# A change to a kernel

A Trainium2 kernel in raw Bass. Each change is traced through the code before it is run; then its result is given, and at the end why.

## The inputs

From the reference program:

~~~python
D_MODEL = 1024
BATCH = 1
SEQ = 512
DEPTH = 2
D_FF = 2816
MLA_HEADS = 4
MLA_NOPE_DIM = 64
MLA_ROPE_DIM = 32
MLA_V_DIM = 64
MLA_Q_LORA = 256
MLA_KV_LORA = 128
DIFF_HEADS = 4
DIFF_QK_DIM = 32
DIFF_V_DIM = 64
NSA_HEADS = 8
NSA_GROUPS = 2
NSA_DK = 64
NSA_DV = 64
CMP_BLOCK = 32
CMP_STRIDE = 16
CMP_HIDDEN = 256
SEL_BLOCK = 64
SEL_TOPK = 16
WINDOW = 512
NSA_Q_BLOCK = 64
ATTN_Q_BLOCK = 128
ROPE_THETA = 10000.0
EPS = 1e-6
NEG = -1e30
FORCE = 1e4
D_MIX = MLA_HEADS * MLA_V_DIM + DIFF_HEADS * DIFF_V_DIM + NSA_HEADS * NSA_DV
IN_SPLITS = (
    MLA_Q_LORA,
    MLA_KV_LORA,
    MLA_ROPE_DIM,
    DIFF_HEADS * 2 * DIFF_QK_DIM,
    DIFF_HEADS * 2 * DIFF_QK_DIM,
    DIFF_HEADS * DIFF_V_DIM,
    NSA_HEADS * NSA_DK,
    3 * 2 * NSA_GROUPS * NSA_DK,
    NSA_HEADS * 3,
)
N_IN = sum(IN_SPLITS)
DEPTH_2 = 1
GRID_W = 64
CTX_LEN = 256
RET_HEADS = 4
RET_DK = 128
RET_DV = 128
RET_CHUNK = 128
GLA_HEADS = 4
GLA_DK = 64
GLA_DV = 128
GLA_RANK = 16
GLA_TAU = 16.0
def setup_inputs(seed=0):
    out = dict(first_inputs(seed))
    for name, value in second_inputs(seed + 1).items():
        if name != "x":
            out[name + "_2"] = value
    return out
def setup_inputs(seed=0):
    import zlib
    import numpy as np
    out = dict(_drawn_inputs(seed))
    spreads = {}
    factors = {'ffn_norm_g': 3.142,
     'mix_norm_g': 2.919,
     'mla_q_norm_g': 8.0,
     'mla_kv_norm_g': 8.0,
     'diff_norm_g': 5.53,
     'nsa_cmp_pos': 8.0,
     'nsa_cmp_b1': 8.0,
     'nsa_gate_b': 8.0,
     'norm1_w_2': 6.953,
     'norm2_w_2': 2.717,
     'ret_norm_w_2': 8.0,
     'gla_norm_w_2': 7.958,
     'norm3_w_2': 7.591}
    for name, (base, spread) in spreads.items():
        noise = np.random.default_rng([zlib.crc32(name.encode()), seed]).standard_normal(out[name].shape)
        drawn = base * np.exp(spread * noise) if base else spread * noise
        out[name] = jnp.asarray(drawn.astype(out[name].dtype))
    for name, factor in factors.items():
        out[name] = (out[name] * factor).astype(out[name].dtype)
    return out
~~~

## The kernel

This version passes the check below. Parts that the changes do not touch are left out, as marked.

~~~python
from contextlib import ExitStack
import numpy as np
import concourse.bass as bass
from concourse import mybir
F32 = mybir.dt.float32
F32R = mybir.dt.float32r
BF16 = mybir.dt.bfloat16
ALU = mybir.AluOpType
ACT = mybir.ActivationFunctionType
AX_X = mybir.AxisListType.X
P = 128
D = 1024
KD = D // P
T = 512
TT = T // P
C = 256
TC = T + C
DEPTH = 2
D_FF = 2816
NF = D_FF // P
EPS = 1e-6
SLOTS = 4
SLOT = KD * P
PARTS = ((0, 8), (8, 8), (16, 6))
FFN_SLOTS = 2 * NF + KD * len(PARTS)
MLA_H, MLA_NOPE, MLA_ROPE = 4, 64, 32
MLA_QK = MLA_NOPE + MLA_ROPE
MLA_QR, MLA_KVR = 256, 128
DIFF_H, DIFF_QK = 4, 32
NSA_H, NSA_G = 8, 2
DV = 64
# ... lines 32 to 40 left out
TILES = ([("cq", IN_CQ, 0), ("cq", IN_CQ + P, 1), ("cq", IN_CKV, 2), ("kr", IN_KR, 0), ("ck", CMP_K, 0), ("cv", CMP_V, 0)]
# ... lines 42 to 45 left out
N_T, N_R = len(TILES), KD // ROW_K
# ... lines 47 to 54 left out
MIX_SLOTS = PROJ_SLOTS + ADA_SLOTS + KD
# ... lines 56 to 63 left out
HEADS = ([("mla", h, 0) for h in range(MLA_H)] + [("diff", h, m) for h in range(DIFF_H) for m in range(2)]
         + [("slc", h, 0) for h in range(NSA_H)] + [("win", h, 0) for h in range(NSA_H)])
NH = len(HEADS)
# ... lines 67 to 73 left out
MIX_Y = KD
RET_H, RET_DK = 4, 128
GLA_H, GLA_DK, GLA_RANK, GLA_TAU = 4, 64, 16, 16.0
# ... lines 77 to 81 left out
IN_2.update(rk_ctx=IN_2["rk"], gk_ctx=IN_2["gk"])
# ... lines 83 to 90 left out
OUTS_2 = []
# ... lines 92 to 106 left out
S_FFN1 = 0
S_MIX2 = S_FFN1 + FFN_SLOTS
S_FFN2 = S_MIX2 + len(SLOTS_2) + KD
SLOTS_ALL = DEPTH * LAYER_SLOTS + S_FFN2 + FFN_SLOTS
assert S_MIX2 % SLOTS == 0 and S_FFN2 % SLOTS == 0
Y_FFN1 = KD
Y_MIX2 = Y_FFN1 + len(PARTS) * KD
Y_FFN2 = Y_MIX2 + KD
# ... lines 115 to 122 left out
NORMS = 3
class Signal:
    def __init__(self, sem, per_layer, start=0):
        self.sem, self.per_layer, self.start = sem, per_layer, start
    def __call__(self, layer, n):
        return self.sem, layer * self.per_layer + (self.start + n)
def build(nc, a, out):
    ctx = ExitStack()
    with ctx:
        top = [(nc.sbuf_base + 63) // 64 * 64]
        def put(name, shape, dt=F32):
            t = nc.alloc_sbuf_tensor_at(name, shape, dt, offset=top[0])
            size = int(np.prod(shape[1:])) * (2 if dt == BF16 else 4)
            top[0] += (size + 31) // 32 * 32
            assert top[0] <= nc.sbuf_usable_end, (name, top[0])
            return t
        def sem(name):
            return ctx.enter_context(nc.semaphore(name))
        def signal(name, per_layer, start=0):
            return Signal(sem(name), per_layer, start)
        x_lat = put("x_lat", [P, KD, T])
# ... lines 144 to 147 left out
        h_hi = put("h_hi", [P, KD, T], F32R)
        h_lo = put("h_lo", [P, KD, T], F32R)
        squares_at = top[0]
        squares = put("squares", [P, 2, TC])
        normed_at = top[0]
        normed = put("normed", [P, 2, TC])
        rstd = put("rstd", [P, TC])
        ident = put("ident", [P, P])
# ... lines 156 to 161 stand in the diff
        rotate = put("rotate", [P, 2, P])
        ident_b = put("ident_b", [P, P], BF16)
# ... lines 164 to 174 left out
        zone = top[0]
        a_hi = put("a_hi", [P, PARTS[0][1], TC], F32R)
        a_lo = put("a_lo", [P, PARTS[0][1], TC], F32R)
        silu_g = put("silu_g", [P, 2, TC])
        gated = put("gated", [P, 2, TC])
# ... lines 180 to 185 stand in the diff
        gain_rows_2 = put("gain_rows_2", [P, P])
        cond = put("cond", [P, KD, 2])
        causal = put("causal", [P, P])
        top[0] = zone
        y_rows = put("y_rows", [P, 2, D])
        top[0] = zone
# ... lines 192 to 229 left out
        top[0] = zone + 4 * (2 * MLA_H * T + TT * MLA_H * DV + 2 * 2 * T + TT * 2 * P + 4 * T + 2 * T + 2 * TT * P)
# ... lines 231 to 233 left out
        top[0] = latents_at
# ... lines 235 to 239 left out
        top[0] = rope_at
# ... lines 241 to 244 left out
        log_steps = put("log_steps", [P, 4, 2 * RET_H])
# ... lines 246 to 251 left out
        top[0] = zone
# ... lines 253 to 294 left out
        psum = ctx.enter_context(nc.psum_tensor("psum", [P, 8, 512], F32))
# ... lines 296 to 304 left out
        lo_ready = sem("lo_ready")
        slot_used = sem("slot_used")
        sq_ready = signal("sq_ready", NORMS * KD)
        sq_used = signal("sq_used", NORMS * (KD - 1), 1)
# ... lines 309 to 317 stand in the diff
        a_lo_ready = signal("a_lo_ready", 2 * NF, 2)
        LAYER_Y = 2 * len(PARTS) * KD + MIX_Y
        x_updated = signal("x_updated", LAYER_Y, KD)
# ... lines 321 to 372 left out
        o_turned = signal("o_turned", 2 * TT)
        o_hi_ready = signal("o_hi_ready", 2 * TT)
# ... lines 375 to 381 stand in the diff
        block2_loaded = sem("block2_loaded")
        ctx_loaded = sem("ctx_loaded")
# ... lines 384 to 444 left out
        FFN_S0 = (0, FFN_SLOTS + MIX_SLOTS)
        FFN_Y0 = (0, len(PARTS) * KD + MIX_Y)
        FFN_N0 = (0, NF)
        LAST = DEPTH
        def slot_of(layer, s):
            return layer * (LAYER_SLOTS // SLOTS) + s // SLOTS, s % SLOTS
        LAT = [(0, 0, T)]
        BOTH = [(0, 0, T), (T, 0, C)]
        def units():
            return [(n, n // PAIRS, n % PAIRS) for n in range(UNITS)]
        MIX_S0, MIX_Y0 = FFN_SLOTS, len(PARTS) * KD
# ... lines 456 to 463 left out
        def halves(hi, lo):
            return (lambda k: hi[:, k, :]), (lambda k: lo[:, k, :])
# ... lines 466 to 508 left out
            def gate_and_up(turn, f, gate, up):
                for i in range(SLOTS):
                    load_slot(turn, i, slot_tile(i), (gate, up)[i % 2][:, :, bass.ds(f + i // 2 * P, P)])
            def ffn(layer, s, gate, up, down, done=0):
                for f0, nf in PARTS:
                    turn, _ = slot_of(layer, s)
                    with sp.Fori(done if f0 == 0 else 0, nf // 2) as it:
                        gate_and_up(turn + it, it * (2 * P) + f0 * P, gate, up)
                    s += 2 * nf
                    turn, _ = slot_of(layer, s)
                    with sp.Fori(0, KD // SLOTS) as it:
                        for i in range(SLOTS):
                            load_slot(turn + it, i, slot_tile(i, nf),
                                      down[:, f0:f0 + nf, bass.ds(it * (SLOTS * P) + i * P, P)])
                    s += KD
# ... lines 524 to 636 left out
        def _(pool):
            for i in range(SLOTS):
                nc.gpsimd.memset(w_raw[:, i, :], 0.0).then_inc(lo_ready, 1)
            with pool.Fori(0, SLOTS_ALL // SLOTS) as turn:
                for i in range(SLOTS):
                    pool.wait_ge(hi_ready, turn * SLOTS + (i + 1))
                    nc.gpsimd.tensor_tensor(w_lo[:, i, :], w_raw[:, i, :], w_hi[:, i, :].bitcast(F32),
                                            ALU.subtract).then_inc(lo_ready, 1)
        @block.scalar
        def _(act):
            def split(turn, pos):
                act.wait_ge(slot_loaded[pos], turn * 16 + 16)
                act.wait_ge(slot_used, turn * SLOTS + (pos + 1))
                nc.scalar.activation(w_hi[:, pos, :], w_raw[:, pos, :], ACT.Copy).then_inc(hi_ready, 1)
            def square(layer, v, y, c, groups):
                act.wait_ge(*x_updated(layer, y - KD + c + 1))
                act.wait_ge(*sq_used(layer, v * (KD - 1) + (0 if c < 2 else max(1, c - 2))))
# ... lines 654 to 665 stand in the diff
                nc.scalar.activation(squares[:, 0, 0:groups[-1][1] + groups[-1][2]], rstd[:, 0:groups[-1][1] + groups[-1][2]], ACT.Square,
# ... lines 667 to 673 stand in the diff
                        else:
                            last = nc.scalar.activation(hi[:, c, :], normed[:, c % 2, o:o + n], ACT.Identity, bias=shift(c, g))
                    last.then_inc(h_hi_ready.sem, 1)
            def ffn(layer, s, f, groups, then, last_ffn=False):
                width = groups[-1][0] + groups[-1][2]
                for part, (f0, nf) in enumerate(PARTS):
                    turn, _ = slot_of(layer, s + SLOTS)
                    with act.Fori(0, nf // 2) as it:
                        for i in range(2):
                            split(turn + it, 2 * i)
                            split(turn + it, 2 * i + 1)
                            tile = it * 2 + (f + f0 + i)
                            act.wait_ge(slot_used, (turn + it) * SLOTS + (2 * i + 2))
                            for g, (o, _, n) in enumerate(groups):
                                last = nc.scalar.activation(silu_g[:, i, o:o + n], psum[:, 3 * i + 2 * g, 0:n], ACT.Silu)
                            last.then_inc(silu_done.sem, 1)
                            act.wait_ge(*gated_ready(layer, tile + 1))
                            nc.scalar.activation(a_hi[:, bass.ds(it * 2 + i, 1), 0:width], gated[:, i:i + 1, 0:width],
                                                 ACT.Copy).then_inc(a_hi_ready.sem, 1)
                    s += 2 * nf
                    turn, _ = slot_of(layer, s + SLOTS)
                    if part < len(PARTS) - 1:
                        with act.Fori(0, KD // SLOTS) as it:
                            for i in range(SLOTS):
                                split(turn + it, i)
                    else:
# ... lines 700 to 705 stand in the diff
            def mixer_projections(layer):
                turn0, _ = slot_of(layer, MIX_S0 + SLOTS)
                ropes = 0
                def copy(dst, src, scale=1.0):
                    return nc.scalar.activation(dst, src, ACT.Copy, scale=scale).then_inc(copied.sem, 1)
                def used(s):
                    act.wait_ge(slot_used, (turn0 - 1) * SLOTS + (SLOTS + s + 1))
# ... lines 713 to 730 left out
                for s in range(N_T):
# ... lines 732 to 739 left out
                    bank = psum[:, s % 2, :]
                    kind, _, place = TILES[s]
                    if kind in ROPED or kind == "ng":
                        if ropes >= 2:
                            act.wait_ge(*roped(layer, ropes - 1))
                        scale = DV ** -0.5 if kind == "nq" else DIFF_QK ** -0.5 if kind == "dq" else 1.0
# ... lines 746 to 801 left out
                for t in range(TT):
# ... lines 803 to 806 left out
                    bank = psum[:, 4 + t, :]
# ... lines 808 to 816 left out
            def attention(layer):
                for t in range(ATT + 1):
                    i, step = t // NH, t % NH
                    if t < ATT:
# ... lines 821 to 831 left out
                        if step == AT_DIFF + 2:
                            act.wait_ge(*diff_step(layer, 4 * i + 2))
                            nc.scalar.activation(diff_stats[:], diff_stats[:], ACT.Sqrt, bias=eps[:, 0:1],
                                                 scale=1.0 / DV).then_inc(diff_std.sem, 1)
                    p = t - 1
                    if t >= 1 and p % 2 == 0:
# ... lines 838 to 841 left out
                        nc.scalar.activation(probs_t[:, 0, 0:n], psum[:, 2, 0:n], ACT.Copy).then_inc(probs_t_act.sem, 1)
                    for half in range(2):
                        if t - 4 - half in ADA_AT:
                            turn, pos = slot_of(layer, MIX_S0 + PROJ_SLOTS + 2 * ADA_AT[t - 4 - half] + half + SLOTS)
                            split(turn, pos)
                turn_o(layer, TT - 1)
            def mixer_output(layer):
                for c in range(KD):
# ... lines 850 to 855 stand in the diff
            for c in range(KD - 1):
                square(0, 0, 0, c, rows)
            act.wait_ge(gains_ready, 1)
            nc.scalar.activation(cond[:], gains_2[:, ROW_COND:ROW_COND + 2 * KD].rearrange("p (g c) -> p c g", g=2), ACT.Silu).then_inc(cond_step, 1)
            act.wait_ge(cond_step, 1)
# ... lines 861 to 878 stand in the diff
            norm_statistics(LAST, 1, Y_FFN1, both)
            norm_high(LAST, 0, [(h_hi, 0, T), (h_ctx_hi, T, C)], lambda c, g: mod[:, g, c:c + 1])
            ffn(LAST, S_FFN1, 0, BOTH, lambda c: square(LAST, 2, Y_MIX2, c, both))
            norm_statistics(LAST, 2, Y_MIX2, both, KD - 1)
            norm_high(LAST, 1, [(h_hi, 0, T), (h_ctx_hi, T, C)], lambda c, g: mod[:, g, 3 * KD + c:3 * KD + c + 1])
            ropes = plain = 0
            for s in range(len(SLOTS_2)):
                outs = [o for o in OUTS_2 if o[0] == s]
                turn, pos = slot_of(LAST, S_MIX2 + s)
                for i, (_, kind, j, t, b) in enumerate(outs):
                    bank = psum[:, b, :]
# ... lines 890 to 907 left out
                    else:
                        dst = {"rv": rv, "gv": gv, "rk_ctx": rk_ctx, "rv_ctx": rv_ctx, "gk_ctx": gk_ctx, "gv_ctx": gv_ctx}[kind]
                        n = dst.shape[2]
                        last = nc.scalar.activation(dst[:, t, :], bank[:, 0:n], ACT.Copy)
                    last.then_inc(copied_2, 1)
                turn, pos = slot_of(LAST, S_MIX2 + s + SLOTS)
# ... lines 914 to 920 stand in the diff
            act.wait_ge(ret_consts_loaded, 32)
            for h in range(RET_H):
# ... lines 923 to 926 left out
                nc.scalar.activation(strip[:, h, MID + P:STRIP], distance[:, MID + P:STRIP], ACT.Exp, scale=fwd).then_inc(strip_exp, 1)
            for way in range(2):
                act.wait_ge(ret_state_done, way + 1)
                nc.scalar.activation(ret_state[:, way], psum[:, way, :].rearrange("p (h e) -> p h e", h=RET_H), ACT.Copy).then_inc(ret_state_ready, 1)
# ... lines 931 to 951 left out
            nc.scalar.activation(chunk_decay[:], psum[:, 2, 0:(TT + TCT) * PAIRS * 4].rearrange("p (n o) -> p n o", o=2), ACT.Exp,
                                 scale=1.0 / GLA_TAU).then_inc(totals_ready, 1)
            copies = 0
            def copy_states(t):
                nonlocal copies
                for way in range(2):
# ... lines 958 to 962 left out
                    for r in range(2):
                        rows = slice(GLA_DK * r, GLA_DK * (r + 1))
# ... lines 965 to 1033 left out
        def _(dve):
# ... lines 1035 to 1041 left out
            nc.vector.memset(eps[:], EPS).then_inc(eps_set, 1)
            def norm_add(layer, v, c, width):
                dve.wait_ge(*sq_ready(layer, v * KD + c + 1))
                if c > 1:
                    dve.wait_ge(*sq_used(layer, v * (KD - 1) + c - 1))
                if c == 1:
                    last = nc.vector.scalar_tensor_tensor(rstd[:, 0:width], squares[:, 0, 0:width], -1.0, squares[:, 1, 0:width], ALU.mult, ALU.subtract)
# ... lines 1049 to 1062 stand in the diff
                if c >= 2:
                    norm_add(0, 0, c - 1, T)
            dve.wait_ge(consts_loaded, CONSTS * 16)
            nc.vector.tensor_copy(ident_b[:], ident[:])
            nc.vector.tensor_copy(causal_b[:], causal[:])
            dve.wait_ge(gains_turned, 1)
# ... lines 1069 to 1074 stand in the diff
            nc.vector.tensor_tensor(cond_halves[:, :, 1, :], cond[:], cond_halves[:, :, 0, :].bitcast(F32), ALU.subtract).then_inc(cond_ready, 1)
            nc.vector.tensor_tensor(cond_sum[:], ident[:, 0:2], ident[:, 2:4], ALU.add).then_inc(cond_ready, 1)
            def norm_apply(layer, v, gain, xs, u=None, shift=None):
                u = v if u is None else u
                width = sum(n for _, _, n, _, _ in xs)
# ... lines 1080 to 1086 stand in the diff
                                                           hi[:, c, :].bitcast(F32), ALU.subtract)
                        else:
                            last = nc.vector.scalar_tensor_tensor(lo[:, c, :], normed[:, c % 2, o:o + n], shift(c, g),
# ... lines 1090 to 1096 stand in the diff
                    last.then_inc(normed_ready.sem, 1)
                    if c >= 1:
                        low(c - 1)
                low(KD - 1)
            def ffn(layer, s, f, y, groups, gate_scale, then):
                width = groups[-1][0] + groups[-1][2]
                for part, (f0, nf) in enumerate(PARTS):
                    with dve.Fori(0, nf // 2) as it:
                        for i in range(2):
                            tile = it * 2 + (f + f0 + i)
                            dve.wait_ge(*silu_done(layer, tile + 1))
                            dve.wait_ge(*a_lo_ready(layer, tile - 1))
                            for g, (o, _, n) in enumerate(groups):
                                up = psum[:, 3 * i + 1, 0:n] if g == 0 else psum[:, 3 * i + 2, n:2 * n]
                                last = nc.vector.tensor_tensor(gated[:, i, o:o + n], silu_g[:, i, o:o + n], up, ALU.mult)
                            last.then_inc(gated_ready.sem, 1)
                            dve.wait_ge(*a_hi_ready(layer, tile + 1))
                            nc.vector.tensor_tensor(a_lo[:, bass.ds(it * 2 + i, 1), 0:width], gated[:, i:i + 1, 0:width],
                                                    a_hi[:, bass.ds(it * 2 + i, 1), 0:width].bitcast(F32),
                                                    ALU.subtract).then_inc(a_lo_ready.sem, 1)
                    s += 2 * nf
                    for c in range(KD):
                        turn, pos = slot_of(layer, s + c)
                        dve.wait_ge(slot_used, turn * SLOTS + (SLOTS + pos + 1))
                        for g, (o, x, n) in enumerate(groups):
                            acc = psum[:, 6 + c % 2, 0:n] if g == 0 else psum[:, 2 + 3 * (c % 2), 0:n]
                            last = nc.vector.scalar_tensor_tensor(x_lat[:, c, :] if g == 0 else x_ctx[:, c, :], acc,
                                                                  gate_scale(c, g), x_lat[:, c, :] if g == 0 else x_ctx[:, c, :],
# ... lines 1125 to 1130 stand in the diff
            def mixer_projections(layer):
                events, ropes, aux_v = 0, 0, 0
                def roped_tile(x, rows, dsts):
# ... lines 1134 to 1149 left out
                def block_taps(v):
# ... lines 1151 to 1155 left out
                    def place(g, odd, x):
                        rows = slice(DV * odd, DV * (odd + 1))
# ... lines 1158 to 1358 left out
            def mixer_output(layer):
                for c in range(KD):
# ... lines 1361 to 1381 stand in the diff
                for c in range(KD):
                    nc.vector.scalar_tensor_tensor(x_lat[:, c, :], x_lat[:, c, :], gain(c), rstd[:, 0:T], ALU.mult, ALU.mult).then_inc(x_updated.sem, 1)
            final_norm(0, lambda c: gains[:, 31 * DEPTH + c:31 * DEPTH + c + 1])
# ... lines 1385 to 1401 left out
            for r in range(2 * RET_H):
# ... lines 1403 to 1409 left out
                nc.vector.tensor_tensor(dst[:, r % RET_H, :], normed[:, 0, 0:T], normed[:, 1, 0:T], ALU.add).then_inc(roped_2, 1)
            flat = decay[:].rearrange("p w h -> p (w h)")
# ... lines 1412 to 1424 stand in the diff
            next_step(nc.vector.tensor_tensor(s2, s, s, ALU.mult))
            next_step(nc.vector.tensor_scalar(a0, s2, 1.0 / 17.0, None, ALU.mult))
# ... lines 1427 to 1559 left out
        def _(pe):
# ... lines 1561 to 1564 left out
                last.then_inc(x_turned, 1)
            pe.wait_ge(*x_updated(0, 0))
# ... lines 1567 to 1576 stand in the diff
            def dense(pos, k0, nk, rhs, outs, before=None):
                for k in range(nk):
                    if before is not None:
                        before(k)
                    for m, (w, r) in enumerate(((w_hi, 0), (w_hi, 1), (w_lo, 0))):
                        for g, dst in enumerate(outs):
                            last = nc.tensor.matmul(dst, w[:, pos, k * P:(k + 1) * P], rhs[g][r](k0 + k),
                                                    start=k == 0 and m == 0, stop=k == nk - 1 and m == 2)
                return last
            def ffn(layer, v, s, f, y, groups, rhs):
                for part, (f0, nf) in enumerate(PARTS):
                    turn, _ = slot_of(layer, s)
                    with pe.Fori(0, nf // 2) as it:
                        for i in range(2):
# ... lines 1591 to 1594 left out
                            for u in range(2):
                                pe.wait_ge(lo_ready, (turn + it) * SLOTS + (SLOTS + 2 * i + u + 1))
                                outs = [psum[:, 3 * i + u, 0:n] if g == 0 else psum[:, 3 * i + 2, u * n:u * n + n]
# ... lines 1598 to 1601 left out
                    turn, _ = slot_of(layer, s)
                    with pe.Fori(0, KD // SLOTS) as it:
                        def activations(k):
                            if k == 0 or k >= nf - 2:
                                pe.wait_ge(*a_lo_ready(layer, f + f0 + max(k, nf - 3) + 1))
                        for i in range(SLOTS):
                            pe.wait_ge(lo_ready, (turn + it) * SLOTS + (SLOTS + i + 1))
                            if len(groups) > 1 and i < 2:
                                pe.wait_ge(*gated_ready(layer, f + f0 + nf - 1 + i))
                            pe.wait_ge(*x_updated(layer, it * SLOTS + (y + i - 1)))
                            outs = [psum[:, 6 + i % 2, 0:n] if g == 0 else psum[:, 2 + 3 * (i % 2), 0:n]
                                    for g, (_, _, n) in enumerate(groups)]
# ... lines 1614 to 1619 stand in the diff
                turn0, _ = slot_of(layer, MIX_S0)
                events, ropes = 0, 0
                flat = squares[:].rearrange("p a n -> p (a n)")
                def weights(s):
                    pe.wait_ge(lo_ready, (turn0 + s // SLOTS) * SLOTS + (SLOTS + s % SLOTS + 1))
# ... lines 1625 to 1762 left out
            def attention(layer):
# ... lines 1764 to 1768 left out
                for t in range(ATT + 2):
# ... lines 1770 to 1809 left out
                    if p >= 0:
                        _, _, v = key_values(*HEADS[p % NH])
# ... lines 1812 to 1833 left out
            def mixer_output(layer):
                pe.wait_ge(*o_lo_ready(layer, 2 * TT))
                for c in range(KD):
                    turn, pos = slot_of(layer, OUT_S0 + c)
                    pe.wait_ge(lo_ready, turn * SLOTS + (SLOTS + pos + 1))
# ... lines 1839 to 1854 stand in the diff
                for t in range(TCT):
                    last = nc.tensor.transpose(psum[:, 2 + c // 2, (c % 2 * TCT + t) * P:(c % 2 * TCT + t + 1) * P], ctx_rows[:, t, c * P:(c + 1) * P], ident[:])
                if c % 2:
# ... lines 1858 to 1864 stand in the diff
                if r >= 2:
                    pe.wait_ge(rot_read_2, r - 1)
                nc.tensor.matmul(psum[:, 4 + r % 2, :], rotate[:, 1, :], squares[:, r % 2, 0:T], start=True, stop=True).then_inc(rotated_2, 1)
# ... lines 1868 to 1873 left out
            for s, (kind, j, k0, nk, cols) in enumerate(SLOTS_2):
                turn, pos = slot_of(LAST, S_MIX2 + s)
                pe.wait_ge(lo_ready, turn * SLOTS + (SLOTS + pos + 1))
                end = k0 + nk == KD
                final = next(i for i in range(s, len(SLOTS_2)) if SLOTS_2[i][2] + SLOTS_2[i][3] == KD)
                outs = [n for n, o in enumerate(OUTS_2) if o[0] == final]
                if k0 == 0:
# ... lines 1881 to 1887 stand in the diff
                            for n, x, size in zip(outs, (lat, context), (T, C)):
                                last = nc.tensor.matmul(psum[:, OUTS_2[n][4], 0:size], w[:, pos, k * P:(k + 1) * P], x[r](k0 + k),
                                                        start=k0 + k == 0 and m == 0, stop=k0 + k == KD - 1 and m == 2)
                else:
                    for n in outs:
                        _, out_kind, _, t, b = OUTS_2[n]
# ... lines 1894 to 2008 left out
            def gla_output(n, c, p):
# ... lines 2010 to 2012 left out
                for r in range(2):
                    rows = slice(GLA_DK * r, GLA_DK * (r + 1))
# ... lines 2015 to 2037 left out
            for h in range(2 * RET_H + 1):
# ... lines 2039 to 2042 left out
                if g >= 0:
# ... lines 2044 to 2046 left out
                    nc.tensor.matmul(psum[:, 2 + g % 2, :], ones[:], squares[:, g % 2, 0:T], start=True, stop=True).then_inc(merge_sum, 1)
            for c in range(KD):
                turn, pos = slot_of(LAST, S_MIX2 + len(SLOTS_2) + c)
                pe.wait_ge(lo_ready, turn * SLOTS + (SLOTS + pos + 1))
                if c >= 2:
# ... lines 2052 to 2058 stand in the diff
                    pe.wait_ge(y_rows_ready, t - 1)
                for c in range(KD):
                    pe.wait_ge(*x_updated(LAST, Y_END + c + 1))
# ... lines 2062 to 2065 left out
def rope_table(dim):
    inv = np.float32(10000.0) ** (-np.arange(0, dim, 2, dtype=np.float32) / np.float32(dim))
    ang = (np.arange(T, dtype=np.float32)[:, None] * inv[None, :]).astype(np.float32)
    rows = np.arange(P) % (dim // 2)
# ... lines 2070 to 2144 left out
~~~

## The check

Each version is built for the chip and then run in the instruction-level simulator with its race detector on. The run must end, and the outputs must be finite and agree with the reference within bounds. A version can fail by a data race, a semaphore race, a deadlock, NaN or inf, wrong values, a read of memory that it has not written, or a refusal by the build. The simulator fills memory that was never written with NaN and refuses most reads of bytes that still belong to an earlier tile.

## Change 1, to the kernel above

~~~diff
--- before.py
+++ after.py
@@ -156,6 +156,7 @@
         ones = put("ones", [P, P])
         gains = put("gains", [P, 70])
         layer_gains = put("layer_gains", [P, 31])
+        next_gains = put("next_gains", [P, KD])
         eps = put("eps", [P, 1])
         rope_at = top[0]
         rope = put("rope", [P, 4, T])
@@ -180,6 +181,13 @@
         x_ctx = put("x_ctx", [P, KD, C])
         h_ctx_hi = put("h_ctx_hi", [P, KD, C], F32R)
         h_ctx_lo = put("h_ctx_lo", [P, KD, C], F32R)
+        top[0] = zone
+        a1_hi = put("a1_hi", [P, PARTS[0][1], T], F32R)
+        a1_lo = put("a1_lo", [P, PARTS[0][1], T], F32R)
+        silu_1 = put("silu_1", [P, 2, T])
+        gated_1 = put("gated_1", [P, 2, T])
+        xg_hi = put("xg_hi", [P, KD, T], F32R)
+        xg_lo = put("xg_lo", [P, KD, T], F32R)
         top[0] = zone
         x_rows = put("x_rows", [P, TT, D])
         gain_rows = put("gain_rows", [P, P])
@@ -309,9 +317,10 @@
         sum_done = signal("sum_done", NORMS)
         std_ready = signal("std_ready", 2 * NORMS)
         rstd_ready = signal("rstd_ready", 2 * NORMS)
-        normed_ready = signal("normed_ready", NORMS * KD)
+        normed_ready = signal("normed_ready", KD)
         h_hi_ready = signal("h_hi_ready", NORMS * KD)
         h_lo_ready = signal("h_lo_ready", NORMS * KD, 2)
+        scaled = signal("scaled", 4 * NF)
         silu_done = signal("silu_done", 2 * NF)
         gated_ready = signal("gated_ready", 2 * NF, 2)
         a_hi_ready = signal("a_hi_ready", 2 * NF)
@@ -375,7 +384,6 @@
         o_lo_ready = signal("o_lo_ready", 2 * TT)
         cond_step = sem("cond_step")
         log_step = sem("log_step")
-        log_exp = sem("log_exp")
         key_step = sem("key_step")
         cond_ready = sem("cond_ready")
         mod_done = sem("mod_done")
@@ -654,12 +662,15 @@
                 for x, o, n in groups:
                     last = nc.scalar.activation(squares[:, c % 2, o:o + n], x[:, c, :], ACT.Square)
                 last.then_inc(sq_ready.sem, 1)
-            def norm_statistics(layer, v, y, groups, done=0):
+            def xg_high(layer, v, y, c, gain):
+                act.wait_ge(*x_updated(layer, y - KD + c + 1))
+                nc.scalar.activation(xg_hi[:, c, :], x_lat[:, c, :], ACT.Identity, scale=gain(c)).then_inc(h_hi_ready.sem, 1)
+            def norm_statistics(layer, v, y, groups, done=0, bank=0):
                 for c in range(done, KD):
                     square(layer, v, y, c, groups)
                 act.wait_ge(*sum_done(layer, v + 1))
                 for g, (x, o, n) in enumerate(groups):
-                    last = nc.scalar.activation(rstd[:, o:o + n], psum[:, g, 0:n], ACT.Abs_reciprocal_sqrt,
+                    last = nc.scalar.activation(rstd[:, o:o + n], psum[:, bank + g, 0:n], ACT.Abs_reciprocal_sqrt,
                                                 bias=eps[:, 0:1], scale=-1.0 / D)
                 last.then_inc(std_ready.sem, 1)
                 act.wait_ge(*std_ready(layer, 2 * v + 1))
@@ -667,7 +678,7 @@
                                      scale=(0.5 / D) ** 0.5).then_inc(std_ready.sem, 1)
             def norm_high(layer, v, groups, shift=None):
                 for c in range(KD):
-                    act.wait_ge(*normed_ready(layer, v * KD + c + 1))
+                    act.wait_ge(*normed_ready(layer, (v * KD if shift else 0) + c + 1))
                     for g, (hi, o, n) in enumerate(groups):
                         if shift is None:
                             last = nc.scalar.activation(hi[:, c, :], normed[:, c % 2, o:o + n], ACT.Copy)
@@ -700,6 +711,31 @@
                         for c in range(KD):
                             if c < SLOTS or not last_ffn:
                                 split(turn + c // SLOTS, c % SLOTS)
+                            if c:
+                                then(c - 1)
+                    s += KD
+            def late_ffn(layer, s, f, then):
+                for part, (f0, nf) in enumerate(PARTS):
+                    turn, _ = slot_of(layer, s + SLOTS)
+                    with act.Fori(0, nf // 2) as it:
+                        for i in range(2):
+                            tile = it * 2 + (f + f0 + i)
+                            split(turn + it, 2 * i)
+                            act.wait_ge(*scaled(layer, it * 4 + (2 * (f + f0 + i) + 1)))
+                            nc.scalar.activation(silu_1[:, i, :], silu_1[:, i, :], ACT.Silu).then_inc(silu_done.sem, 1)
+                            split(turn + it, 2 * i + 1)
+                            act.wait_ge(*gated_ready(layer, tile + 1))
+                            nc.scalar.activation(a1_hi[:, bass.ds(it * 2 + i, 1), :], gated_1[:, i:i + 1, :],
+                                                 ACT.Copy).then_inc(a_hi_ready.sem, 1)
+                    s += 2 * nf
+                    turn, _ = slot_of(layer, s + SLOTS)
+                    if part < len(PARTS) - 1:
+                        with act.Fori(0, KD // SLOTS) as it:
+                            for i in range(SLOTS):
+                                split(turn + it, i)
+                    else:
+                        for c in range(KD):
+                            split(turn + c // SLOTS, c % SLOTS)
                             if c:
                                 then(c - 1)
                     s += KD
@@ -850,6 +886,7 @@
                     turn, pos = slot_of(layer, OUT_S0 + SLOTS + c)
                     split(turn, pos)
                     if c:
+                        xg_high(layer, 2, FFN_Y0[1], c - 1, lambda c: layer_gains[:, KD + c:KD + c + 1])
                         square(layer, 2, FFN_Y0[1], c - 1, [(x_lat, 0, T)])
             act.wait_ge(eps_set, 1)
             rows = [(x_lat, 0, T)]
@@ -861,18 +898,24 @@
             nc.scalar.activation(cond_halves[:, :, 0, :], cond[:], ACT.Copy).then_inc(cond_step, 1)
             for i in range(SLOTS):
                 split(0, i)
+            for c in range(KD - 1):
+                xg_high(0, 0, 0, c, lambda c: next_gains[:, c:c + 1])
             with act.Fori(0, DEPTH) as layer:
-                norm_statistics(layer, 0, 0, rows, KD - 1)
-                norm_high(layer, 0, [(h_hi, 0, T)])
-                ffn(layer, FFN_S0[0], FFN_N0[0], LAT, lambda c: square(layer, 1, MIX_Y0, c, rows))
+                xg_high(layer, 0, 0, KD - 1, lambda c: next_gains[:, c:c + 1])
+                norm_statistics(layer, 0, 0, rows, KD - 1, 5)
+                late_ffn(layer, FFN_S0[0], FFN_N0[0], lambda c: square(layer, 1, MIX_Y0, c, rows))
                 norm_statistics(layer, 1, MIX_Y0, rows, KD - 1)
                 norm_high(layer, 1, [(h_hi, 0, T)])
                 mixer_projections(layer)
                 attention(layer)
                 mixer_output(layer)
-                norm_statistics(layer, 2, FFN_Y0[1], rows, KD - 1)
-                norm_high(layer, 2, [(h_hi, 0, T)])
-                ffn(layer, FFN_S0[1], FFN_N0[1], LAT, lambda c: square(layer + 1, 0, 0, c, rows))
+                xg_high(layer, 2, FFN_Y0[1], KD - 1, lambda c: layer_gains[:, KD + c:KD + c + 1])
+                norm_statistics(layer, 2, FFN_Y0[1], rows, KD - 1, 5)
+                def next_norm(c):
+                    xg_high(layer + 1, 0, 0, c, lambda c: next_gains[:, c:c + 1])
+                    square(layer + 1, 0, 0, c, rows)
+                late_ffn(layer, FFN_S0[1], FFN_N0[1], next_norm)
+            xg_high(LAST, 0, 0, KD - 1, lambda c: next_gains[:, c:c + 1])
             norm_statistics(LAST, 0, 0, rows, KD - 1)
             act.wait_ge(ctx_ready, KD // 2)
             both = [(x_lat, 0, T), (x_ctx, T, C)]
@@ -914,7 +957,7 @@
                 split(turn, pos)
                 if s == len(SLOTS_2) - 5:
                     act.wait_ge(log_step, 1)
-                    nc.scalar.activation(log_steps[:, 1, :], log_steps[:, 0, :], ACT.Exp).then_inc(log_exp, 1)
+                    nc.scalar.activation(log_steps[:, 1, :], log_steps[:, 0, :], ACT.Exp).then_inc(log_step, 1)
                 if s == len(SLOTS_2) - 2:
                     act.wait_ge(key_step, 1)
                     nc.scalar.activation(key_decay[:], key_decay[:], ACT.Exp).then_inc(key_step, 1)
@@ -1049,14 +1092,19 @@
                 else:
                     last = nc.vector.tensor_tensor(rstd[:, 0:width], rstd[:, 0:width], squares[:, c % 2, 0:width], ALU.subtract)
                 last.then_inc(sq_used.sem, 1)
-            def inverse_root(layer, v, groups):
+            def xg_low(layer, v, c, gain):
+                dve.wait_ge(*h_hi_ready(layer, v * KD + c + 1))
+                nc.vector.scalar_tensor_tensor(xg_lo[:, c, :], x_lat[:, c, :], gain(c), xg_hi[:, c, :].bitcast(F32),
+                                               ALU.mult, ALU.subtract).then_inc(h_lo_ready.sem, 1)
+            def inverse_root(layer, v, groups, bank=0, done=True):
                 dve.wait_ge(*std_ready(layer, 2 * v + 2))
                 for g, (o, n) in enumerate(groups):
-                    last = nc.vector.scalar_tensor_tensor(squares[:, 0, o:o + n], psum[:, g, 0:n], -D * EPS, squares[:, 0, o:o + n], ALU.add, ALU.mult)
+                    last = nc.vector.scalar_tensor_tensor(squares[:, 0, o:o + n], psum[:, bank + g, 0:n], -D * EPS, squares[:, 0, o:o + n], ALU.add, ALU.mult)
                 last.then_inc(rstd_ready.sem, 1)
                 dve.wait_ge(*rstd_ready(layer, 2 * v + 1))
                 nc.vector.scalar_tensor_tensor(rstd[:, 0:o + n], squares[:, 0, 0:o + n], 1.5, rstd[:, 0:o + n], ALU.add, ALU.mult).then_inc(rstd_ready.sem, 1)
-                dve.wait_ge(*rstd_ready(layer, 2 * v + 2))
+                if done:
+                    dve.wait_ge(*rstd_ready(layer, 2 * v + 2))
             for c in range(KD):
                 dve.wait_ge(x_turned, c + 1)
                 nc.vector.tensor_copy(x_lat[:, c, :], psum[:, c, :]).then_inc(x_updated.sem, 1)
@@ -1069,6 +1117,7 @@
             nc.vector.tensor_copy(gains_2[:], psum[:, 7, P + N_MOD * KD:2 * P])
             for g in range(2):
                 nc.vector.tensor_copy(mod[:, g, :], psum[:, 7, P:P + N_MOD * KD])
+            nc.vector.tensor_copy(next_gains[:], psum[:, 7, 0:KD])
             nc.vector.tensor_copy(gains[:, 0:70], psum[:, 7, 0:70]).then_inc(gains_ready, 1)
             dve.wait_ge(gains_ready, 1)
             dve.wait_ge(cond_step, 2)
@@ -1080,7 +1129,7 @@
                 norm_add(layer, v, KD - 1, width)
                 inverse_root(layer, v, [(o, n) for _, o, n, _, _ in xs])
                 def low(c):
-                    dve.wait_ge(*h_hi_ready(layer, u * KD + c + 1))
+                    dve.wait_ge(*h_hi_ready(layer, KD + u * KD + c + 1 if shift else u * KD + c + 1))
                     for g, (_, o, n, hi, lo) in enumerate(xs):
                         if shift is None:
                             last = nc.vector.tensor_tensor(lo[:, c, :], normed[:, c % 2, o:o + n],
@@ -1090,7 +1139,7 @@
                                                                   hi[:, c, :].bitcast(F32), ALU.add, ALU.subtract)
                     last.then_inc(h_lo_ready.sem, 1)
                 for c in range(KD):
-                    dve.wait_ge(*h_lo_ready(layer, u * KD + c - 1))
+                    dve.wait_ge(*h_lo_ready(layer, KD + u * KD + c - 1 if shift else u * KD + c - 1))
                     for g, (x, o, n, _, _) in enumerate(xs):
                         last = nc.vector.scalar_tensor_tensor(normed[:, c % 2, o:o + n], x[:, c, :], gain(c, g),
                                                               rstd[:, o:o + n], ALU.mult, ALU.mult)
@@ -1125,6 +1174,35 @@
                                                                   ALU.mult, ALU.add)
                         last.then_inc(x_updated.sem, 1)
                         if part == len(PARTS) - 1 and c >= 2:
+                            then(c - 1)
+                    s += KD
+                    y += KD
+            def late_ffn(layer, v, s, f, y, then):
+                inverse_root(layer, v, [(0, T)], 5, False)
+                for part, (f0, nf) in enumerate(PARTS):
+                    turn, _ = slot_of(layer, s)
+                    with dve.Fori(0, nf // 2) as it:
+                        for i in range(2):
+                            tile = it * 2 + (f + f0 + i)
+                            dve.wait_ge(*rstd_ready(layer, 2 * v + 2))
+                            dve.wait_ge(slot_used, (turn + it) * SLOTS + (SLOTS + 2 * i + 1))
+                            nc.vector.tensor_tensor(silu_1[:, i, :], psum[:, 3 * i, :], rstd[:, 0:T], ALU.mult).then_inc(scaled.sem, 1)
+                            dve.wait_ge(slot_used, (turn + it) * SLOTS + (SLOTS + 2 * i + 2))
+                            dve.wait_ge(*a_lo_ready(layer, tile - 1))
+                            nc.vector.tensor_tensor(gated_1[:, i, :], psum[:, 3 * i + 1, :], rstd[:, 0:T], ALU.mult).then_inc(scaled.sem, 1)
+                            dve.wait_ge(*scaled(layer, it * 4 + (2 * (f + f0 + i) + 2)))
+                            dve.wait_ge(*silu_done(layer, tile + 1))
+                            nc.vector.tensor_tensor(gated_1[:, i, :], gated_1[:, i, :], silu_1[:, i, :], ALU.mult).then_inc(gated_ready.sem, 1)
+                            dve.wait_ge(*a_hi_ready(layer, tile + 1))
+                            nc.vector.tensor_tensor(a1_lo[:, bass.ds(it * 2 + i, 1), :], gated_1[:, i:i + 1, :],
+                                                    a1_hi[:, bass.ds(it * 2 + i, 1), :].bitcast(F32),
+                                                    ALU.subtract).then_inc(a_lo_ready.sem, 1)
+                    s += 2 * nf
+                    for c in range(KD):
+                        turn, pos = slot_of(layer, s + c)
+                        dve.wait_ge(slot_used, turn * SLOTS + (SLOTS + pos + 1))
+                        nc.vector.scalar_tensor_tensor(x_lat[:, c, :], psum[:, 6 + c % 2, :], 0.5, x_lat[:, c, :], ALU.mult, ALU.add).then_inc(x_updated.sem, 1)
+                        if part == len(PARTS) - 1 and c >= 1:
                             then(c - 1)
                     s += KD
                     y += KD
@@ -1361,21 +1439,37 @@
                     turn, pos = slot_of(layer, OUT_S0 + c)
                     dve.wait_ge(slot_used, turn * SLOTS + (SLOTS + pos + 1))
                     nc.vector.tensor_tensor(x_lat[:, c, :], psum[:, 6 + c % 2, :], x_lat[:, c, :], ALU.add).then_inc(x_updated.sem, 1)
+                    if c >= 1:
+                        xg_low(layer, 2, c - 1, lambda c: layer_gains[:, KD + c:KD + c + 1])
                     if c >= 2:
                         norm_add(layer, 2, c - 1, T)
+            for c in range(KD - 1):
+                xg_low(0, 0, c, lambda c: next_gains[:, c:c + 1])
             with dve.Fori(0, DEPTH) as layer:
+                xg_low(layer, 0, KD - 1, lambda c: next_gains[:, c:c + 1])
+                dve.wait_ge(*h_lo_ready(layer, KD))
+                norm_add(layer, 0, KD - 1, T)
                 nc.vector.tensor_copy(lam_layer[:], lam_consts[:, bass.ds(layer * 2, 2)])
+                nc.vector.tensor_copy(next_gains[:], gains[:, bass.ds(layer * 31 + 31, KD)])
                 nc.vector.tensor_copy(layer_gains[:], gains[:, bass.ds(layer * 31, 31)]).then_inc(layer_gains_ready.sem, 1)
                 dve.wait_ge(*layer_gains_ready(layer, 1))
                 lats = [(x_lat, 0, T, h_hi, h_lo)]
-                norm_apply(layer, 0, lambda c, g: layer_gains[:, c:c + 1], lats)
-                ffn(layer, FFN_S0[0], FFN_N0[0], FFN_Y0[0], LAT, lambda c, g: 0.5, lambda c: norm_add(layer, 1, c, T))
+                def mixer_norm(c):
+                    if c:
+                        norm_add(layer, 1, c, T)
+                late_ffn(layer, 0, FFN_S0[0], FFN_N0[0], FFN_Y0[0], mixer_norm)
                 norm_apply(layer, 1, lambda c, g: layer_gains[:, GAIN_MIX + c:GAIN_MIX + c + 1], lats)
                 mixer_projections(layer)
                 attention(layer)
                 mixer_output(layer)
-                norm_apply(layer, 2, lambda c, g: layer_gains[:, KD + c:KD + c + 1], lats)
-                ffn(layer, FFN_S0[1], FFN_N0[1], FFN_Y0[1], LAT, lambda c, g: 0.5, lambda c: norm_add(layer + 1, 0, c, T))
+                xg_low(layer, 2, KD - 1, lambda c: layer_gains[:, KD + c:KD + c + 1])
+                norm_add(layer, 2, KD - 1, T)
+                def next_norm(c):
+                    xg_low(layer + 1, 0, c, lambda c: next_gains[:, c:c + 1])
+                    if c:
+                        norm_add(layer + 1, 0, c, T)
+                late_ffn(layer, 2, FFN_S0[1], FFN_N0[1], FFN_Y0[1], next_norm)
+            xg_low(LAST, 0, KD - 1, lambda c: next_gains[:, c:c + 1])
             def final_norm(v, gain):
                 norm_add(LAST, v, KD - 1, T)
                 inverse_root(LAST, v, [(0, T)])
@@ -1412,13 +1506,13 @@
             lg = log_decay[:].rearrange("p w h -> p (w h)")
             a0, u, s, s2 = (log_steps[:, i, :] for i in range(4))
             nc.vector.scalar_tensor_tensor(a0, flat, -1.0, flat, ALU.mult, ALU.min).then_inc(log_step, 1)
-            steps = 1
+            steps = 2
             def next_step(op):
                 nonlocal steps
                 op.then_inc(log_step, 1)
                 steps += 1
                 dve.wait_ge(log_step, steps)
-            dve.wait_ge(log_exp, 1)
+            dve.wait_ge(log_step, 2)
             next_step(nc.vector.tensor_scalar(s, u, 2.0, None, ALU.add))
             next_step(nc.vector.reciprocal(s, s))
             next_step(nc.vector.tensor_tensor(s, s, u, ALU.mult))
@@ -1567,10 +1661,10 @@
             pe.wait_ge(consts_loaded, CONSTS * 16)
             nc.tensor.transpose(psum[:, 7, 0:70], gain_rows[0:70, :], ident[0:70, 0:70])
             nc.tensor.transpose(psum[:, 7, P:2 * P], gain_rows_2[:], ident[:]).then_inc(gains_turned, 1)
-            def norm_sums(layer, v, widths):
+            def norm_sums(layer, v, widths, bank=0):
                 pe.wait_ge(*sq_used(layer, (v + 1) * (KD - 1)))
                 for g, (o, n) in enumerate(widths):
-                    last = nc.tensor.matmul(psum[:, g, 0:n], ones[:], rstd[:, o:o + n], start=True, stop=True)
+                    last = nc.tensor.matmul(psum[:, bank + g, 0:n], ones[:], rstd[:, o:o + n], start=True, stop=True)
                 last.then_inc(sum_done.sem, 1)
             def rows_ready(layer, v):
                 return lambda k: pe.wait_ge(*h_lo_ready(layer, v * KD + k + 1))
@@ -1614,6 +1708,34 @@
                             last = dense(i, 0, nf, [tuple((lambda k, h=h, o=o, n=n: h[:, k, o:o + n]) for h in (a_hi, a_lo))
                                                     for o, _, n in groups], outs, activations if i == 0 else None)
                             last.then_inc(slot_used, 1)
+                    s += KD
+                    y += KD
+            def late_ffn(layer, v, s, f, y):
+                def gate_and_up(turn, tile, i, first=False):
+                    pe.wait_ge(*gated_ready(layer, tile - 1))
+                    for u in range(2):
+                        pe.wait_ge(lo_ready, turn * SLOTS + (SLOTS + 2 * i + u + 1))
+                        dense(2 * i + u, 0, KD, [xg], [psum[:, 3 * i + u, :]], rows_ready(layer, v) if first and u == 0 else None).then_inc(slot_used, 1)
+                        if first and u == 0:
+                            norm_sums(layer, v, [(0, T)], 5)
+                for part, (f0, nf) in enumerate(PARTS):
+                    turn, _ = slot_of(layer, s)
+                    if part == 0:
+                        for i in range(2):
+                            gate_and_up(turn, f + f0 + i, i, i == 0)
+                    with pe.Fori(1 if part == 0 else 0, nf // 2) as it:
+                        for i in range(2):
+                            gate_and_up(turn + it, it * 2 + (f + f0 + i), i)
+                    s += 2 * nf
+                    turn, _ = slot_of(layer, s)
+                    with pe.Fori(0, KD // SLOTS) as it:
+                        def activations(k):
+                            if k == 0 or k >= nf - 2:
+                                pe.wait_ge(*a_lo_ready(layer, f + f0 + max(k, nf - 3) + 1))
+                        for i in range(SLOTS):
+                            pe.wait_ge(lo_ready, (turn + it) * SLOTS + (SLOTS + i + 1))
+                            pe.wait_ge(*x_updated(layer, it * SLOTS + (y + i - 1)))
+                            dense(i, 0, nf, [halves(a1_hi, a1_lo)], [psum[:, 6 + i % 2, :]], activations if i == 0 else None).then_inc(slot_used, 1)
                     s += KD
                     y += KD
             def mixer_projections(layer):
@@ -1839,16 +1961,14 @@
                     if c >= 2:
                         pe.wait_ge(*x_updated(layer, MIX_Y0 + c - 1))
                     dense(pos, 0, KD, [lat], [psum[:, 6 + c % 2, :]]).then_inc(slot_used, 1)
-            lat = halves(h_hi, h_lo)
+            lat, xg = halves(h_hi, h_lo), halves(xg_hi, xg_lo)
             with pe.Fori(0, DEPTH) as layer:
-                norm_sums(layer, 0, [(0, T)])
-                ffn(layer, 0, FFN_S0[0], FFN_N0[0], FFN_Y0[0], LAT, [lat])
+                late_ffn(layer, 0, FFN_S0[0], FFN_N0[0], FFN_Y0[0])
                 norm_sums(layer, 1, [(0, T)])
                 mixer_projections(layer)
                 attention(layer)
                 mixer_output(layer)
-                norm_sums(layer, 2, [(0, T)])
-                ffn(layer, 2, FFN_S0[1], FFN_N0[1], FFN_Y0[1], LAT, [lat])
+                late_ffn(layer, 2, FFN_S0[1], FFN_N0[1], FFN_Y0[1])
             norm_sums(LAST, 0, [(0, T)])
             pe.wait_ge(ctx_loaded, 16)
             for c in range(KD):
@@ -1858,7 +1978,7 @@
                     last.then_inc(ctx_turned, 1)
             context = halves(h_ctx_hi, h_ctx_lo)
             norm_sums(LAST, 1, [(0, T), (T, C)])
-            ffn(LAST, 0, S_FFN1, 0, Y_FFN1, BOTH, [lat, context])
+            ffn(LAST, 1, S_FFN1, 0, Y_FFN1, BOTH, [lat, context])
             norm_sums(LAST, 2, [(0, T), (T, C)])
             def rotation(r, n):
                 pe.wait_ge(copied_2, n + 1)
@@ -1881,7 +2001,7 @@
                     for n in outs:
                         bank_free(n)
                 if nk == KD:
-                    last = dense(pos, 0, KD, [lat], [psum[:, OUTS_2[outs[0]][4], :]], rows_ready(LAST, 1) if s == 0 else None)
+                    last = dense(pos, 0, KD, [lat], [psum[:, OUTS_2[outs[0]][4], :]], rows_ready(LAST, 2) if s == 0 else None)
                 elif kind == "gates":
                     for k in range(nk):
                         for m, (w, r) in enumerate(((w_hi, 0), (w_hi, 1), (w_lo, 0))):
@@ -2052,7 +2172,7 @@
                     pe.wait_ge(*x_updated(LAST, Y_MIX2 + c - 1))
                 dense(pos, 0, KD, [lat], [psum[:, 6 + c % 2, :]], (lambda k: pe.wait_ge(merge_lo, k + 1)) if c == 0 else None).then_inc(slot_used, 1)
             norm_sums(LAST, 3, [(0, T)])
-            ffn(LAST, 2, S_FFN2, NF, Y_FFN2, LAT, [lat])
+            ffn(LAST, 3, S_FFN2, NF, Y_FFN2, LAT, [lat])
             norm_sums(LAST, 4, [(0, T)])
             for t in range(TT):
                 if t >= 2:
~~~

### Trace

1. Hunks in order.
 - New persistent `next_gains` [P, 8].
 - Zone overlay: `a1_hi`, `a1_lo`, `silu_1`, `gated_1`, `xg_hi`, `xg_lo`.
 - `normed_ready` drops to KD per layer; `scaled` is new at 4*NF; `log_exp` goes and `log_step` takes its increment.
 - ACT: `xg_high`, a bank argument, a `normed_ready` index, `late_ffn`, mixer output, layer loop.
 - DVE: `xg_low`, `inverse_root(bank, done)`, offset KD on `h_hi_ready`/`h_lo_ready` when `shift` is given, `late_ffn`, loop, log steps.
 - PE: `norm_sums` bank 5, `late_ffn`, loop, LAST indices raised by one.

2. Layout, bytes from `zone`. `a1_hi` 0–16384, `a1_lo` –32768, `silu_1` –36864, `gated_1` –40960, `xg_hi` –57344, `xg_lo` –73728. The old run ends with `h_ctx_lo` at 86016, so the maximum does not grow; `next_gains` adds 32 bytes. Does the startup xg write hit loaded rows? `x_rows` is 0–16384, and the gain rows, `cond` and `causal` printed after it end below 40960. `a1_lo` covers `cond`, but DVE writes it after its own reads of `cond` and after `cond_step` 2. The placements in lines 192 to 294 are left out.

3. Startup gains. `nc.vector.tensor_copy(next_gains[:], psum[:, 7, 0:KD])` has no increment; the next DVE copy raises `gains_ready`. ACT passes `act.wait_ge(gains_ready, 1)` before `xg_high`, and the Trainium skill's PSUM page states that the VectorE queue is strict FIFO. The `gains_2` copy, likewise without an increment, is read by ACT behind the same wait. Later refills take columns 31–38 and 62–69 of 70. ACT's last reader of the old values is `xg_high(KD-1)`, whose `h_hi_ready` is awaited in `xg_low` before the refill.

4. Counts of `h_hi_ready` and `h_lo_ready`, 24 per layer: `xg` v=0 gives 8, `norm_high` v=1 gives 8, `xg` v=2 gives 8. Does LAST shift? `next_norm` in layer 1 raises 7 and the line after the loop the eighth, all in LAST. Hence `KD + u * KD` on DVE, and PE `ffn(LAST, 1`, `rows_ready(LAST, 2)`, `ffn(LAST, 3`. They agree: u=0 pairs with v=1, u=1 with 2, u=2 with 3. `normed_ready` has 8 per layer, so LAST starts at 16; with a shift, v=0 waits 17 upward and v=1 waits 25 upward. That matches.

5. First trip of PE `late_ffn`, layer 0. Tile 0: `gated_ready(0, -1)` is 2-1=1, under the start of 2. Slot 0 goes to bank 0 with k=0..7 waiting for xg, then `norm_sums` goes to bank 5. Could this deadlock? ACT does `xg_high(7)`, square 7, then awaits `sum_done`. DVE does `xg_low(7)`, `norm_add(7)`, then awaits `std_ready`. PE needs slot 0's `lo_ready`, given by the split already done (startup `split(0, i)`, or mixer output's last four splits). `sq_used` 7 comes from `norm_add(7)`. Nothing waits backwards.

6. Then ACT `split(turn, 0)` awaits slot 0's use, already raised by PE. DVE awaits `rstd_ready` 2 and slot 0, and writes `silu_1[:, 0]`; `scaled` is 1. ACT applies Silu. DVE awaits slot 1 and writes `gated_1`; `scaled` is 2. DVE waits 2 and `silu_done` 1, multiplies, and `gated_ready` becomes 3. ACT splits slot 1, copies to `a1_hi`; DVE writes `a1_lo`. A tile uses two `scaled`; 44 tiles give 88 = 4*22. For it=3, part 0, i=1: tile 7, ACT waits 12+3=15 = 2*7+1. The cycle is clean.

7. Bank reuse. Tile 2 writes bank 0 after `gated_ready(0, 1)`=3, that is tile 0's product. That product is issued only after `scaled` 2, so both PSUM reads of tile 0 have completed. Layer 1 tile 0 waits 44+1=45, tile 42 done, the last tile on banks 0 and 1. Tile 1 waits 46, tile 43 done. Banks 3 and 4 close too.

8. Bank 5: do attention or startup readers linger? `norm_sums` v=2 awaits `sq_used` from DVE's `norm_add(7)`, which follows mixer output, and PE entered that only after `o_lo_ready` 2*TT. At startup `x_updated(0, 0)` covers all eight turned banks. ACT reads bank 5 after `sum_done`, DVE after `std_ready` 2v+2, which ACT raises after its read. Engines alternate under semaphores. Attention's own bank lines are left out.

9. `rstd` now lives through the whole FFN. Who overwrites it? `norm_add` runs only in the last part's down loop, after the final scale was awaited by `dve.wait_ge(*scaled(...+2))`. ACT's next write follows `sum_done` of the next norm. The `squares` reader in `inverse_root` is finished by the loop's `rstd_ready(layer, 2 * v + 2)`, which stands in for the wait dropped by `done=False`.

10. End of FFN2, layer 0: down c=1. ACT splits c=1 once PE used it, then `xg_high(1, 0, 0, 0)` awaits `x_updated` 56+1. Layer 0's last part gives 8+48+1=57 on c=0. DVE at c=1 updates, then `xg_low` awaits that `h_hi_ready`. PE's c=2 needs update 0, already made. At c=3 ACT's square 2 needs `sq_used` 1, raised by DVE at c=2. For c=7 the `KD-1` items come at the next loop head. No cycle. Does xg get overwritten under PE? The xg write needs a down result, and PE issues downs after all gates; the PSUM page says matmuls complete in program order.

11. `a1` across parts: `a1_hi` of part 1 follows `gated_ready`, which follows `slot_used` of part 1's gate, behind part 0's downs on PE. Down c=2 of part 0 waits 8+1=9, update 0 done, so bank 6 is free.

12. Mixer output reads `lat`, the `h` buffers, not the zone; `xg_high(layer, 2, ...)` writes the zone only after `x_updated` of that output, hence after attention. In LAST, `xg_lo` chunks 2–5 lie over `x_ctx` and chunks 6–7 over the start of `h_ctx_hi`. DVE itself writes `xg_lo`, and ACT writes `h_ctx_hi` after `normed_ready`, raised later by DVE. When the context rows are loaded, and where they lie, is left out.

13. `log_step`: DVE raises 1, ACT waits 1 and raises 2, DVE waits 2, then `next_step` raises 3 and waits 3 from `steps = 2`. Two raisers, but each increment is ordered behind a wait on the former. Other waits on the name, if any, are in lines left out.

14. Legality and values. DVE scales have one PSUM input each. ACT writes F32R with a [P, 1] scale; `xg_lo` subtracts `xg_hi` from x*gain. Scaling the matmul by `rstd` per token commutes with the contraction, since `norm_sums` with `ones` fills every partition with the same sum. The 0.5 factor is kept.

15. Weighing: no printed line fails. The riskiest access is the early xg write into the zone while older work may still live there; it is closed by `act.wait_ge(*x_updated(...))` after mixer output, and at startup by offsets above `x_rows`. The residue is hidden zone placement, the context load foremost. The forecast is a pass.

Verdict before the run: it passes the check (chance of passing: 83 in 100).

### Result

The version passed the check. It also gave the right result on a Trainium2 chip.

## Why change 1 passed

A near version failed with a data race:

~~~text
RaceCondition: Single-core race (core 0)
WRITE(next_gains_62) without proper synchronization with prior op READ(next_gains_62) which is DVE instruction #45, but this WRITE is only synchronized with DVE instructions through #42.
[cut]
~~~

From that version to this one:

~~~diff
--- before.py
+++ after.py
@@ -1097,5 +1097,5 @@
                 nc.vector.scalar_tensor_tensor(xg_lo[:, c, :], x_lat[:, c, :], gain(c), xg_hi[:, c, :].bitcast(F32),
                                                ALU.mult, ALU.subtract).then_inc(h_lo_ready.sem, 1)
-            def inverse_root(layer, v, groups, bank=0):
+            def inverse_root(layer, v, groups, bank=0, done=True):
                 dve.wait_ge(*std_ready(layer, 2 * v + 2))
                 for g, (o, n) in enumerate(groups):
@@ -1104,5 +1104,6 @@
                 dve.wait_ge(*rstd_ready(layer, 2 * v + 1))
                 nc.vector.scalar_tensor_tensor(rstd[:, 0:o + n], squares[:, 0, 0:o + n], 1.5, rstd[:, 0:o + n], ALU.add, ALU.mult).then_inc(rstd_ready.sem, 1)
-                dve.wait_ge(*rstd_ready(layer, 2 * v + 2))
+                if done:
+                    dve.wait_ge(*rstd_ready(layer, 2 * v + 2))
             for c in range(KD):
                 dve.wait_ge(x_turned, c + 1)
@@ -1178,6 +1179,5 @@
                     y += KD
             def late_ffn(layer, v, s, f, y, then):
-                norm_add(layer, v, KD - 1, T)
-                inverse_root(layer, v, [(0, T)], 5)
+                inverse_root(layer, v, [(0, T)], 5, False)
                 for part, (f0, nf) in enumerate(PARTS):
                     turn, _ = slot_of(layer, s)
@@ -1185,4 +1185,5 @@
                         for i in range(2):
                             tile = it * 2 + (f + f0 + i)
+                            dve.wait_ge(*rstd_ready(layer, 2 * v + 2))
                             dve.wait_ge(slot_used, (turn + it) * SLOTS + (SLOTS + 2 * i + 1))
                             nc.vector.tensor_tensor(silu_1[:, i, :], psum[:, 3 * i, :], rstd[:, 0:T], ALU.mult).then_inc(scaled.sem, 1)
@@ -1447,4 +1448,6 @@
             with dve.Fori(0, DEPTH) as layer:
                 xg_low(layer, 0, KD - 1, lambda c: next_gains[:, c:c + 1])
+                dve.wait_ge(*h_lo_ready(layer, KD))
+                norm_add(layer, 0, KD - 1, T)
                 nc.vector.tensor_copy(lam_layer[:], lam_consts[:, bass.ds(layer * 2, 2)])
                 nc.vector.tensor_copy(next_gains[:], gains[:, bass.ds(layer * 31 + 31, KD)])
@@ -1461,4 +1464,5 @@
                 mixer_output(layer)
                 xg_low(layer, 2, KD - 1, lambda c: layer_gains[:, KD + c:KD + c + 1])
+                norm_add(layer, 2, KD - 1, T)
                 def next_norm(c):
                     xg_low(layer + 1, 0, c, lambda c: next_gains[:, c:c + 1])
~~~

The place where it could most easily break is the refill of `next_gains` at the top of the layer loop. `xg_low` reads `next_gains[:, c:c + 1]` on DVE as a scalar operand, and a few instructions later DVE itself runs `nc.vector.tensor_copy(next_gains[:], gains[:, bass.ds(layer * 31 + 31, KD)])`. The checker wants a completion wait between them even on one engine.

Here `dve.wait_ge(*h_lo_ready(layer, KD))` supplies it: start 2 plus 8 means all eight `xg_low` of that norm have completed, so every read of the old gains is over. ACT's reads close too: the `xg_low` for chunk 7 waits `h_hi_ready` for chunk 7.

The near version lacked that wait. Its loop head went from `xg_low` straight to the copies, and `norm_add` stood inside `late_ffn`. Its message names a WRITE of `next_gains_62` against a READ by DVE instruction #45, with the write synchronized only through #42; `xg_low` is the only DVE reader of `next_gains` in the printed code, so the read is an `xg_low` call.

The rule comes from the message. The Trainium skill says a same-engine read-after-write is not made safe by the drain; for this write-after-read it states no such measurement, and calls the VectorE queue strict FIFO. Whether the near version harms a chip was not run.

The trace in hindsight. The forecast was right, but the deciding place was half examined. Step 3 closed the refill with "ACT's last reader of the old values is `xg_high(KD-1)`, whose `h_hi_ready` is awaited in `xg_low` before the refill". That is true of ACT, yet DVE's own `xg_low` reads the same bytes, and the added `dve.wait_ge(*h_lo_ready(layer, KD))` was not mentioned. Step 9 did account for `done=False`. The counts in steps 4, 5, 6, 7, 10 and 13 recount correctly. Steps 2, 8, 12, 13 and 15 leave something to left-out lines: zone placement, attention's banks, the context load, other `log_step` waits. The pass settles those doubts for the simulator, and the right result on a chip agrees.

To carry over. When a loop refills a small gain tile in place, list its readers on the refilling engine as well as on the others, and find the completion wait that covers the last of them.
